# A change to a kernel

A Trainium2 kernel in Tile. Each change is traced through the code before it is run; then its result is given, and at the end why.

## The inputs

From the reference program:

~~~python
D_MODEL = 2048
BATCH = 1
SEQ = 256
DEPTH = 2
W_CONV = D_MODEL // 2
HEAD_DIM = 64
N_Q_HEADS = (D_MODEL // 2) // HEAD_DIM
N_KV_HEADS = N_Q_HEADS // 4
GQA_GROUP = N_Q_HEADS // N_KV_HEADS
W_ATT = N_Q_HEADS * HEAD_DIM
W_KV = N_KV_HEADS * HEAD_DIM
W_MIX = W_CONV + W_ATT
IN_SPLITS = [W_CONV, W_CONV, W_CONV, W_ATT, W_KV, W_KV, W_ATT]
W_IN = sum(IN_SPLITS)
CONV_WIDTH = 31
CONV_PAD = CONV_WIDTH // 2
WINDOW = 128
BLK = 128
NUM_BUCKETS = 32
MAX_DISTANCE = 128
PLE_DIM = 256
EPS = 1e-6
NEG = -1e30
DEPTH_2 = 1
D_MIX = D_MODEL
RWKV_HEAD = 64
RWKV_WIDTH = D_MIX // 2
RWKV_HEADS = RWKV_WIDTH // RWKV_HEAD
DECAY_LORA = 64
AAA_LORA = 64
GATE_LORA = 160
GN_EPS = 64e-5
QK_NOPE = 128
QK_ROPE = 64
V_HEAD = 128
MLA_WIDTH = D_MIX - RWKV_WIDTH
MLA_HEADS = MLA_WIDTH // V_HEAD
Q_LORA = 512
KV_LORA = 512
ROPE_THETA = 10000.0
Q_BLOCK = 128
D_FF = 5632
CONV_W = 3
NORM_EPS = 1e-6
NEG_INF = -1e30
D_IN = sum(IN_SPLITS_2)
_drawn_inputs = setup_inputs
def setup_inputs(seed=0):
    out = dict(first_inputs(seed))
    for name, value in second_inputs(seed + 1).items():
        if name != "x":
            out[name + "_2"] = value
    return out
def setup_inputs(seed=0):
    import zlib
    import numpy as np
    out = dict(_drawn_inputs(seed))
    spreads = {}
    factors = {'norm_g': 4.811,
     'conv_b': 3.686,
     'cln_g': 6.134,
     'cln_b': 7.198,
     'sink': 8.0,
     'pe_g': 3.612,
     'rwkv_w2_2': 32.399,
     'rwkv_k_k_2': 15.575,
     'rwkv_gn_w_2': 11.149,
     'rwkv_gn_b_2': 31.183,
     'mla_q_norm_g_2': 8.0,
     'mla_kv_norm_g_2': 5.586,
     'ffn_conv_b_2': 19.193,
     'rwkv_k_a_2': 3.38,
     'ffn_norm_g_2': 5.172}
    for name, (base, spread) in spreads.items():
        noise = np.random.default_rng([zlib.crc32(name.encode()), seed]).standard_normal(out[name].shape)
        drawn = base * np.exp(spread * noise) if base else spread * noise
        out[name] = jnp.asarray(drawn.astype(out[name].dtype))
    for name, factor in factors.items():
        out[name] = (out[name] * factor).astype(out[name].dtype)
    return out
~~~

## The kernel

This version passes the check below. Parts that the changes do not touch are left out, as marked.

~~~python
from contextlib import ExitStack
import numpy as np
import concourse.bass as bass
import concourse.tile as tile
from concourse import mybir
F32 = mybir.dt.float32
F32R = mybir.dt.float32r
I32 = mybir.dt.int32
AF = mybir.ActivationFunctionType
ALU = mybir.AluOpType
PSUM = bass.MemoryType.PSUM
DRAM = bass.MemoryType.DRAM
D = 2048
KD = D // 128
SEQ = 256
EPS = 1e-6
NEG = -1e30
NREL = 511
def _const_block():
    p = np.arange(128)
    f = np.arange(128)
    t = np.arange(64)
# ... lines 23 to 49 left out
_CB = _const_block()
# ... lines 51 to 54 left out
def _const_array():
    return np.ascontiguousarray(np.concatenate([v.astype(np.float32) for v in _CB.values()], axis=1))
def _bucket_onehot():
# ... lines 58 to 70 left out
    return oh
def bc(ap, n):
    p, x = ap.shape
    return ap.unsqueeze(1).to_broadcast([p, n, x])
class Split:
    def __init__(self, slots):
        self.slots = [t[:].rearrange("p (k u) c -> p k u c", u=2) for t in slots]
    def _part(self, k, n, u):
        t = self.slots[k // 4]
        return t[:, k % 4, u, :] if n is None else t[:, k % 4 : k % 4 + n, u, :]
    def hi(self, k, n=None):
        return self._part(k, n, 0)
    def lo(self, k, n=None):
        return self._part(k, n, 1)
    def both(self, k):
        return self.slots[k // 4][:, k % 4]
class Kern:
    HP, RP = 1200, 6000
    def __init__(self, ctx, tc, A, out, dbg=None):
        self.ctx, self.tc, self.nc, self.A, self.out, self.dbg = ctx, tc, tc.nc, A, out, dbg
        pool = lambda name, bufs, **kw: ctx.enter_context(tc.tile_pool(name=name, bufs=bufs, **kw))
        self.cp = pool("cp", 1)
        self.xs = pool("xs", 8)
        self.wr = pool("wr", 4)
        self.wp = pool("wp", 3)
        self.dr = pool("dr", 1, space=DRAM)
        self.uid = 0
        self.vcols = {}
    def nm(self, s):
        self.uid += 1
        return f"{s}_{self.uid}"
    def psum(self, kind, shape, name):
        if self.ph == "b":
            kind = "m" if kind == "tr" else kind
            n = 2 if kind == "p" else 1
        else:
            n = 1 if kind == "o" else 2
        return self.ps.tile(shape, F32, tag=kind, bufs=n, name=self.nm(name))
    def behind(self, ins, other):
        self.tc.add_manual_dep(ins.ins, other.ins.name,
                               mybir.DependencyInfo(mybir.DependencyClass.NoSync, mybir.DependencyReason.DATA), reason="order")
    def dump(self, name, ap):
        if self.dbg and name in self.dbg:
            self.nc.sync.dma_start(self.dbg[name], ap)
    def dump_h(self, name):
        if self.dbg and name in self.dbg:
            for u in range(2):
                self.nc.sync.dma_start(self.dbg[name][:, 8 * u : 8 * u + 8, :], self.hT[u][:])
    def load_consts(self):
        nc, A = self.nc, self.A
        c = self.cp.tile([128, 256], F32, name="cblk")
        self.ident, self.ones = c[:, 0:128], c[:, 128:256]
        self.c = {"ident": self.ident, "ones": self.ones}
        with self.tc.high_priority(offset=20000):
            nc.sync.dma_start(self.ident, A["c_blk"][:, 0:128])
        nc.gpsimd.memset(self.ones, 1.0)
    def vec_cols(self, key, rows, pool=None, eng=None):
# ... lines 128 to 130 left out
        st = self.wk.tile([128, 128], F32, tag="vst", bufs=2, name=self.nm("vst"))
# ... lines 132 to 139 left out
        ps = self.psum("tr", [128, 512], "vps")
        nc.tensor.transpose(ps[:, :n], st[:n, :], self.ident[:n, :n])
        cols = (pool or self.cp).tile([128, n], F32, name=f"vc_{key}")
# ... lines 143 to 149 left out
    def rsqrt(self, in_ap, scale, eps, tag, pool=None, op1=ALU.add):
# ... lines 151 to 153 left out
        t = lambda s: self.w1.tile([p, n], F32, tag=f"rs{s}_{n}" + ("g" if tag == "rkg" else ""), name=self.nm("rs"))
        x, t1 = t("x"), t("t")
        y = pool.tile([p, n], F32, tag=tag, name=self.nm(tag))
# ... lines 157 to 160 left out
        for _ in range(3):
# ... lines 162 to 165 left out
    def rs_cols(self, acc, scale, eps, tag, mul=None, pool=None, halve=True):
        nc = self.nc
        pc = self.psum("m" if self.ph == "b" else "o", [128, 2], "pc")
        n = acc.shape[1]
        if n == 2 and halve:
            n = 1
            nc.vector.tensor_tensor(acc[:, 0, :], acc[:, 0, :], acc[:, 1, :], ALU.add)
        for b in range(2):
            for t in range(n):
                nc.tensor.matmul(pc[:, b : b + 1], lhsT=acc[:, t, b * 128 : b * 128 + 128], rhs=self.ones[:, 0:1],
                                 start=(t == 0), stop=(t == n - 1))
        src = pc[:]
        if mul is not None:
            m = self.wk.tile([128, 2], F32, tag="rcm", name=self.nm("rcm"))
            nc.vector.tensor_tensor(m[:], pc[:], mul, ALU.mult)
            nc.vector.tensor_tensor(m[:], m[:], mul, ALU.mult)
            src = m[:]
        return self.rsqrt(src, scale, eps, tag, pool=pool)
    def bcast(self, rc, tag, pool=None, out=None):
        nc = self.nc
        if self.ph == "b":
            rx = self.wk.tile([128, 2, 128], F32, tag="ko", name=self.nm("rbx"))
        else:
            rx = self.w1.tile([128, 2, 128], F32, tag="rbx", name=self.nm("rbx"))
        nc.vector.tensor_copy(rx[:], rc.unsqueeze(2).to_broadcast([128, 2, 128]))
        pt = self.psum("tr", [128, 2, 128], "rbp")
        for b in range(2):
            nc.tensor.transpose(pt[:, b, :], rx[:, b, :], self.ident)
        r = out or (pool or self.wk).tile([128, SEQ], F32, tag=tag, name=self.nm(tag))
        nc.scalar.copy(r[:], pt[:].rearrange("p b c -> p (b c)"))
        return r
    def slot(self, dt, name):
        return self.xs.tile([128, 8, SEQ], dt, tag="x8", name=self.nm(name))
    def new_split(self, n=4):
        return Split([self.slot(F32R, "xs") for _ in range(n)])
    @staticmethod
    def at(T, k, n=None):
        t = T[k // 8]
        return t[:, k % 8, :] if n is None else t[:, k % 8 : k % 8 + n, :]
    def split_pair(self, S, kt, src):
        nc = self.nc
        h, l = S.hi(kt, 2), S.lo(kt, 2)
        nc.scalar.copy(h, src)
        nc.vector.tensor_tensor(l, src, h.bitcast(F32), ALU.subtract)
    def split_scaled(self, S, kt, src, g):
        nc = self.nc
        h, l = S.hi(kt), S.lo(kt)
        nc.scalar.activation(h, src, AF.Copy, scale=g)
        nc.vector.scalar_tensor_tensor(l, src, g, h.bitcast(F32), ALU.mult, ALU.subtract)
    def wsplit(self, src, shape):
        nc = self.nc
        hi = self.wp.tile(shape, F32R, tag="whi", name=self.nm("whi"))
        lo = self.wp.tile(shape, F32R, tag="wlo", name=self.nm("wlo"))
        nc.scalar.copy(hi[:], src)
        self.lo = nc.vector.tensor_tensor(lo[:], src, hi[:].bitcast(F32), ALU.subtract)
        return hi, lo
    def chunks(self, w, row0, kts, c0, nt, pieces=None):
        nc = self.nc
        raws = []
        for b in range(0, len(kts), 4):
            ks = kts[b : b + 4]
            hp = self.tc.high_priority(offset=self.early.pop(0) if self.early else self.HP)
            hp.__enter__()
            assert ks == list(range(ks[0], ks[0] + len(ks)))
            r = self.wr.tile([128, 4, 256], F32, tag="wraw", name=self.nm("wraw"))
            o = 0
            for p0, n in pieces or [(c0, nt * 128)]:
                src = w[row0 + ks[0] * 128 : row0 + (ks[-1] + 1) * 128, p0 : p0 + n]
                nc.sync.dma_start(r[:, : len(ks), o : o + n], src.rearrange("(k p) c -> p k c", p=128))
                o += n
            raws.append((r, ks))
            hp.__exit__(None, None, None)
        return raws
    def lin(self, w, row0, kts, c0, S, nt=2, tokens=False):
        nc = self.nc
        ps = self.pl.tile([128, 2, SEQ], F32, tag="lin", name=self.nm("lin"))
        first, last = (0, kts[0]), (nt - 1, kts[-1])
        for r, ks in self.chunks(w, row0, kts, c0, nt):
            n = len(ks)
            with self.tc.high_priority(offset=self.HP):
                hi, lo = self.wsplit(r[:, :n, : nt * 128], [128, n, nt * 128])
            if ks[0] == kts[0]:
                self.lo0 = self.lo
            for i, k in enumerate(ks):
                for t in range(nt):
                    ts = slice(t * 128, t * 128 + 128)
                    h, l, xh_, xl_ = hi[:, i, ts], lo[:, i, ts], S.hi(k), S.lo(k)
                    if tokens:
                        h, l, xh_, xl_ = xh_[:, ts], xl_[:, ts], hi[:, i, :], lo[:, i, :]
                    nc.tensor.matmul(ps[:, t, :], lhsT=h, rhs=xh_, start=((t, k) == first), stop=False)
                    nc.tensor.matmul(ps[:, t, :], lhsT=h, rhs=xl_, start=False, stop=False)
                    nc.tensor.matmul(ps[:, t, :], lhsT=l, rhs=xh_, start=False, stop=((t, k) == last))
        return ps
    def wide(self, w, row0, kts, c0, S, nt=2, pieces=None):
        nc = self.nc
        if self.ph == "c":
            whole = self.ps.tile([128, 2, 2, SEQ], F32, tag="pair", bufs=3, name=self.nm("lin"))
            ps, halves = [whole[:, t] for t in range(nt)], [whole[:]]
        else:
            ps = [self.pl.tile([128, 2, SEQ], F32, tag="lin", name=self.nm("lin"))[:] for _ in range(nt)]
            halves = [p.unsqueeze(1) for p in ps]
        for r, ks in self.chunks(w, row0, kts, c0, nt, pieces):
            n = len(ks)
            with self.tc.high_priority(offset=self.HP):
                hi, lo = self.wsplit(r[:, :n, : nt * 128], [128, n, nt * 128])
            for t in range(nt):
                ts = slice(t * 128, t * 128 + 128)
                for i, k in enumerate(ks):
                    nc.tensor.matmul(ps[t].rearrange("p u c -> p (u c)"), lhsT=hi[:, i, ts], rhs=S.both(k).rearrange("p u c -> p (u c)"),
                                     start=(k == kts[0]), stop=False)
                    nc.tensor.matmul(ps[t][:, 0, :], lhsT=lo[:, i, ts], rhs=S.hi(k), start=False, stop=(k == kts[-1]))
        return halves
    def fold(self, out, halves):
        t = 0
        for p in halves:
            o = out[:, t : t + p.shape[1], :]
            self.nc.scalar.copy(o, p[:, :, 1, :])
            self.nc.vector.tensor_tensor(o, o, p[:, :, 0, :], ALU.add)
            t += p.shape[1]
    def stat_new(self):
        if self.ph == "b":
            return {"n": 0, "acc": self.sqt()}
        return {"n": 0, "acc": self.wk.tile([128, 2, SEQ], F32, tag="acc", bufs=self.accb, name=self.nm("acc"))}
    def sqt(self):
        if self.ph == "b":
            return self.wk.tile([128, 2, SEQ], F32, tag="ko", name=self.nm("sq"))
        return self.w1.tile([128, 2, SEQ], F32, tag="sq", name=self.nm("sq"))
    def stat_add(self, st, src, scale_cols=None):
        nc = self.nc
        first = st["n"] == 0
        st["n"] += 1
        dst = st["acc"] if first else self.sqt()
        if scale_cols is None:
            nc.scalar.activation(dst[:], src, AF.Square)
        else:
            for t in range(2):
                nc.scalar.activation(dst[:, t, :], src[:, t, :], AF.Square, scale=scale_cols[t])
        if not first:
            nc.vector.tensor_tensor(st["acc"][:], st["acc"][:], dst[:], ALU.add)
    def load_x(self):
        nc, A = self.nc, self.A
        self.hT = [self.w1.tile([128, 8, SEQ], F32, name=f"hT{u}") for u in range(2)]
        x = A["x"][0]
        S = self.new_split()
# ... lines 310 to 312 left out
        sums = self.wk.tile([128, 2, 4], F32, tag="xsum", bufs=1, name="xsum")
# ... lines 314 to 331 left out
        for half, xr in enumerate(xrs):
            for b in range(2):
                sq = self.w1.tile([128, 2, SEQ], F32, tag="sq", name=self.nm("sq"))
                ins = nc.scalar.activation(sq[:].rearrange("p a c -> p (a c)"), xr[:, b, :], AF.Square, accum_out=sums[:, b, half : half + 1])
                self.behind(ins, last)
        rc = self.wk.tile([128, 2], F32, tag="rcm", name="rc0")
# ... lines 338 to 340 left out
    def bias_table(self):
        nc, A = self.nc, self.A
        rb = self.w1.tile([33, 16], F32, tag="rb", name="rb")
        oh = self.w1.tile([33, NREL], F32, tag="sq", name="oh")
# ... lines 345 to 347 left out
        ps = self.psum("o", [16, NREL], "bps")
        nc.tensor.matmul(ps[:], lhsT=rb[:], rhs=oh[:], start=True, stop=True)
        F = self.w1.tile([16, NREL], F32, tag="sq", name="bF")
        nc.vector.tensor_copy(F[:], ps[:])
        self.btab = self.dr.tile([16, 128, NREL], F32, name="btab")
        self.bF = F
    def bias_write(self, j, other):
        hs = slice(4 * j, 4 * j + 4)
        ins = self.nc.scalar.dma_start(self.btab[hs], self.bF[hs].unsqueeze(1).to_broadcast([4, 128, NREL]))
        self.behind(ins, other)
    def bias_src(self, h):
        flat = self.btab[h].rearrange("a b -> (a b)")
        n = 128 * (NREL - 1)
        return flat[127 : 127 + n].rearrange("(q c) -> q c", c=NREL - 1)[:, :384]
    def silu_pair(self, ps, r2, tag, bufs=2):
        nc = self.nc
        z = self.wk.tile([128, 2, SEQ], F32, tag=tag, bufs=bufs, name=self.nm("z"))
        nc.vector.tensor_tensor(z[:], ps[:], r2, ALU.mult)
        nc.scalar.activation(z[:], z[:], AF.Silu)
        return z
    def gated(self, pv, pg, r2, other):
        nc = self.nc
        sg = self.w1.tile([128, 2, SEQ], F32, tag="sg", name=self.nm("sg"))
        ap = self.wk.tile([128, 2, SEQ + 30], F32, tag="apad", bufs=4, name=self.nm("apad"))
        nc.gpsimd.memset(ap[:, :, 0:15], 0.0)
        nc.gpsimd.memset(ap[:, :, SEQ + 15 : SEQ + 30], 0.0)
        cur = ap[:, :, 15 : 15 + SEQ]
# ... lines 375 to 381 left out
    def layer1(self, i, S, st):
        nc, A = self.nc, self.A
        w_in = A["w_in"][i]
        kall = list(range(KD))
# ... lines 386 to 391 left out
        cy = self.w1.tile([128, 8, SEQ], F32, tag="cy", name=self.nm("cy"))
        apads = []
        ps = []
# ... lines 395 to 406 left out
        V = self.v1[i]
        pk = self.lin(w_in, 0, kall, 4096, S)
        kT = self.w1.tile([128, 2, SEQ], F32, tag="sg", name=self.nm("kT"))
# ... lines 410 to 418 left out
        vd = self.w1.tile([128, 2, 4, 64], F32, tag="vd", name=self.nm("vd"))
        for b in range(2):
            nc.scalar.activation(vd[:, b].rearrange("p j c -> p (j c)"), pv[:, b, :], AF.Copy, scale=rc[:, b : b + 1])
        Y = self.new_split()
        tail = None
        for j in range(4):
            pq = self.lin(w_in, 0, kall, 3072 + j * 256, S)
            q = self.wk.tile([128, 2, SEQ], F32, tag="q", name=self.nm("q"))
            nc.vector.scalar_tensor_tensor(q[:], pq[:], 0.125, r2, ALU.mult, ALU.mult)
            qs = self.wk.tile([128, 4, SEQ], F32R, tag="qs", name=self.nm("qs"))
# ... lines 429 to 434 left out
            gz = self.wk.tile([128, 2, SEQ], F32, tag="gz", name=self.nm("gz"))
# ... lines 436 to 438 left out
            if j == 2:
                E = self.embed_new(i)
# ... lines 441 to 453 left out
        acc = self.wk.tile([128, 2, SEQ], F32, tag="acc", bufs=self.accb, name=self.nm("lnacc"))
        for c in range(0, 8, 2):
# ... lines 456 to 459 left out
            else:
                sq = self.w1.tile([128, 2, SEQ], F32, tag="sq", name=self.nm("sq"))
# ... lines 462 to 484 left out
        X = self.new_split()
# ... lines 486 to 492 left out
        N = self.new_split()
        st2 = self.stat_new()
        gn = self.ng[i + 1]
        for j in range(8):
            ps = self.lin(A["w_pg"][i], 0, kall, j * 256, X)
            sg = self.w1.tile([128, 2, SEQ], F32, tag="sg", name=self.nm("sg"))
            nc.scalar.activation(sg[:], ps[:], AF.Sigmoid)
            e = self.wk.tile([128, 2, SEQ], F32, tag="q", name=self.nm("e"))
# ... lines 501 to 513 left out
    def attend1(self, i, j, q, vd, gz, Y):
        nc = self.nc
        sk = self.sink[i][:, 4 * j : 4 * j + 4]
        mx = self.wk.tile([128, 4, 2], F32, tag="mx", name=self.nm("mx"))
        den = self.wk.tile([128, 4, 2], F32, tag="den", name=self.nm("den"))
        ex = self.wk.tile([128, 4, 2], F32, tag="ex", name=self.nm("ex"))
        s4 = []
        for g in range(4):
            h = 4 * j + g
            bt = self.wk.tile([128, 384], F32, tag="bt", name=self.nm("bt"))
# ... lines 524 to 529 left out
            s = self.wk.tile([128, 2, SEQ], F32, tag="s", bufs=4, name=self.nm("s"))
# ... lines 531 to 545 left out
        for g in range(4):
# ... lines 547 to 551 left out
            pT = self.wk.tile([128, 2, SEQ], F32, tag="pT", name=self.nm("pT"))
# ... lines 553 to 557 left out
        on = self.wk.tile([128, 2, 4, 64], F32, tag="pT", name=self.nm("on"))
# ... lines 559 to 567 left out
    def embed_new(self, i):
        nc, A = self.nc, self.A
        pr = self.w1.tile([128, 2, 256], F32, tag="pr", name=self.nm("pr"))
        nc.gpsimd.dma_start(pr[:], A["p"][i, 0].rearrange("(b p) c -> p b c", p=128))
        ps = self.psum("tr", [128, 2, SEQ], "ppt")
        for t in range(2):
            for b in range(2):
                nc.tensor.transpose(ps[:, t, b * 128 : b * 128 + 128], pr[:, b, t * 128 : t * 128 + 128], self.ident)
        P = self.w1.tile([128, 4, SEQ], F32R, tag="pp", name=self.nm("pp"))
        nc.scalar.copy(P[:, 0:2, :], ps[:])
        nc.vector.tensor_tensor(P[:, 2:4, :], ps[:], P[:, 0:2, :].bitcast(F32), ALU.subtract)
        return {"P": P, "st": self.stat_new(), "tab": self.dr.tile([128, KD, SEQ], F32, name=f"etab{i}")}
    def embed_part(self, i, q, E):
        nc, P = self.nc, E["P"]
        r = self.rawk(self.A["w_pe"][i], q * 512, 512, 0, 2)
        hi, lo = self.wsplit(r[:], [128, 2, 512])
        for j in (2 * q, 2 * q + 1):
            pe = self.pl.tile([128, 2, SEQ], F32, tag="lin", name=self.nm("lin"))
            for t in range(2):
                o = (j % 2) * 256 + t * 128
                self.mm3(pe[:, t, :], [(hi[:, k, o : o + 128], lo[:, k, o : o + 128], P[:, k, :], P[:, 2 + k, :]) for k in range(2)])
            ev = self.wk.tile([128, 2, SEQ], F32, tag="q", name=self.nm("ev"))
            self.stat_add(E["st"], pe[:])
            for t in range(2):
                nc.scalar.activation(ev[:, t, :], pe[:, t, :], AF.Copy, scale=self.v1[i]["pe_g"][:, 2 * j + t : 2 * j + t + 1])
            nc.gpsimd.dma_start(E["tab"][:, 2 * j : 2 * j + 2, :], ev[:])
    def embed_scale(self, E):
        return self.bcast(self.rs_cols(E["st"]["acc"], 1.0 / D, EPS, "rc")[:], "re", pool=self.w1)
    def shift_pair(self, ps, m, out):
        nc = self.nc
        n = len(ps)
        pp = self.wk.tile([128, 2, SEQ + 1], F32, tag="pp", bufs=1, name=self.nm("pp"))
        nc.gpsimd.memset(pp[:, :, 0:1], 0.0)
        cur = pp[:, :n, 1 : SEQ + 1]
        self.fold(cur, ps)
        nc.vector.tensor_tensor(cur, cur, bc(self.rr[:], n), ALU.mult)
        for t in range(n):
            nc.scalar.activation(out[t], pp[:, t, 1 : SEQ + 1], AF.Copy, scale=self.omu[:, m + t : m + t + 1])
            nc.vector.scalar_tensor_tensor(out[t], pp[:, t, 0:SEQ], self.mu[:, m + t : m + t + 1], out[t], ALU.mult, ALU.add)
    def t2(self, name, tag="t2"):
        return self.wk.tile([128, 2, SEQ], F32, tag=tag, bufs={"t2": 3, "kk": 1, "OT": 3}[tag], name=self.nm(name))
    def mixers(self, upto):
        nc, A = self.nc, self.A
        w = A["w_in_2"][0]
        kall = list(range(KD))
        X = self.X2
        v2 = lambda ap: ap.rearrange("(k p) -> k p", p=128)
        o1 = CB["dup"][0]
        cb = self.w1.tile([128, o1 - 256], F32, name="cblk2")
# ... lines 617 to 620 left out
        self.kdr = [self.dr.tile([128, 3, 2, SEQ], F32, name=f"kdr{G}") for G in range(4)]
        self.ydr = self.dr.tile([128, 8, SEQ], F32, name="ydr")
        va = self.vb
        omka = self.cp.tile([128, 8], F32, name="omka")
        nc.vector.tensor_scalar(omka[:], va["ka"], -1.0, 1.0, ALU.mult, ALU.add)
        self.omka = omka
        self.mu = self.vcols["c"][:, 0:27]
        self.omu = self.w1.tile([128, 27], F32, name="omu")
        nc.vector.tensor_scalar(self.omu[:], self.mu, -1.0, 1.0, ALU.mult, ALU.add)
        ps = self.wide(w, 0, kall, 3072, X)
        hw = self.sqt()
        self.hwz = self.w1.tile([128, SEQ], F32, name="hwz")
        self.hg = self.w1.tile([128, 2, SEQ], F32, name="hg")
        self.shift_pair(ps, 24, [hw[:, 0, :], hw[:, 1, :]])
        nc.scalar.activation(self.hwz[0:64, :], hw[0:64, 0, :], AF.Tanh)
        nc.scalar.copy(self.hwz[64:128, :], hw[64:128, 0, :])
        nc.scalar.activation(self.hg[:, 0, :], hw[:, 1, :], AF.Sigmoid)
        ps = self.wide(w, 0, kall, None, X, nt=1, pieces=[(3296, 64), (4384, 64)])
        kpe = self.wk.tile([128, SEQ], F32, tag="r", bufs=1, name="kpe")
        self.shift_pair(ps, 26, [kpe[:]])
        nc.gpsimd.memset(self.hg[0:32, 1, :], 0.0)
        nc.scalar.activation(self.hg[32:64, 1, :], kpe[32:64, :], AF.Sigmoid)
        self.make_sets()
        for G in range(4):
            if G == 3:
                self.mla_inputs(w, X)
            if G == 0:
                self.mla_tables(kpe)
            self.rkv_lin(G, w, X)
            with self.tc.high_priority(offset=self.RP):
                P = self.rwkv_prepare(G)
# ... lines 652 to 658 left out
        self.mla_s = self.slot(F32, "mla"), self.slot(F32, "mla")
        Ym = self.new_split(2)
        rf = self.wk.tile([128, SEQ], F32, tag="r", bufs=1, name="rf")
        self.bcast(self.rfc[:], None, out=rf)
        for hp in range(4):
            self.mla_pair(hp, cq, ck, Ym)
        wo = A["w_out_2"][0]
        Yr = self.new_split(2)
        h2 = [self.slot(F32, "h2") for _ in range(2)]
        for u in range(2):
# ... lines 669 to 672 left out
        def load_y(G):
            yt = self.sqt()
            nc.gpsimd.dma_start(yt[:], self.ydr[:, 2 * G : 2 * G + 2, :])
            self.split_pair(Yr, 2 * G, yt[:])
        for G in range(3):
            load_y(G)
        for j in range(8):
            ps = self.wide(wo, 0, list(range(6)), j * 256, Yr)
            hh = self.at(h2, 2 * j, 2)
            for t in range(2):
                for u in range(2):
                    nc.vector.tensor_tensor(hh[:, t, :], hh[:, t, :], ps[t][:, 0, u, :], ALU.add)
        for j in range(8):
            ps = self.wide(wo, 1024, list(range(8)), j * 256, Ym)
            hh = self.at(h2, 2 * j, 2)
            for t in range(2):
                for u in range(2):
                    nc.vector.tensor_tensor(hh[:, t, :], hh[:, t, :], ps[t][:, 0, u, :], ALU.add)
# ... lines 691 to 694 left out
        self.x2 = self.dr.tile([128, KD, SEQ], F32, name="x2")
        self.XF = self.new_split()
        stx = self.stat_new()
        for j in range(8):
            ps = self.lin(wo, 0, [6, 7], j * 256, Yr)
            hh = self.at(h2, 2 * j, 2)
            nc.vector.tensor_tensor(hh, hh, ps[:], ALU.add)
            nc.gpsimd.dma_start(self.x2[:, 2 * j : 2 * j + 2, :], hh)
            for t in range(2):
                self.split_scaled(self.XF, 2 * j + t, hh[:, t, :], vf["fg"][:, 2 * j + t : 2 * j + t + 1])
            self.stat_add(stx, hh)
        if self.dbg and "x2" in self.dbg:
            nc.sync.dma_start(self.dbg["x2"], self.x2[:])
        self.rxc = self.rs_cols(stx["acc"], 1.0 / D, EPS, "rxc", pool=self.cp)
        self.rx = self.bcast(self.rxc[:], "rx", pool=self.cp)
    def mla_inputs(self, w, X):
        nc = self.nc
        cq, ck = Split([self.slot(F32R, "cq")]), Split([self.slot(F32R, "ck")])
        for dst, c0, g, rn in ((cq, 3360, "qg", "rq"), (ck, 3872, "kg", "rkv")):
            st = self.stat_new()
            for j in range(2):
                ps = self.wide(w, 0, list(range(KD)), c0 + 256 * j, X)
                y = self.t2("cy", "OT")
                self.fold(y, ps)
                self.stat_add(st, y[:])
                for t in range(2):
                    c = 2 * j + t
                    self.split_scaled(dst, c, y[:, t, :], self.vb[g][:, c : c + 1])
# ... lines 723 to 725 left out
            if rn == "rq":
                self.rq = q
            else:
                self.rkv, self.rkvc = q, rc
        self.cqk = cq, ck
    def head_scale(self, sq, scale, eps, op1, kind, tag):
# ... lines 732 to 739 left out
        pb = self.psum(kind, [128, 2, SEQ], "pb")
        rx = self.t2("rx", tag)[:].rearrange("p b (t h c) -> p b t h c", t=2, h=2)
        nc.vector.tensor_copy(rx, rv.unsqueeze(4).to_broadcast([128, 2, 2, 2, 64]))
        for t in range(2):
            for b in range(2):
# ... lines 745 to 747 left out
    def rkv_lin(self, G, w, X):
        nc, V = self.nc, self.vb
        for u, c0 in enumerate((1024, 0, 2048)):
            ps = self.wide(w, 0, list(range(KD)), c0 + G * 256, X)
            m0 = c0 // 128 + 2 * G
            o = self.wk.tile([128, 2, SEQ], F32, tag="ko", name=self.nm("ko"))
            self.shift_pair(ps, m0, [o[:, 0, :], o[:, 1, :]])
            nc.gpsimd.dma_start(self.kdr[G][:, u], o[:])
    def rwkv_prepare(self, G):
        nc, A, V = self.nc, self.A, self.vb
        C = float(np.exp(-0.5))
        col = lambda key, t: V[key][:, 2 * G + t : 2 * G + t + 1]
# ... lines 760 to 762 left out
        krv = [self.wk.tile([128, 2, SEQ], F32, tag=t, bufs=1, name=self.nm(t)) for t in ("k_", "r_", "v_")]
# ... lines 764 to 766 left out
        la = self.wk.tile([128, 256], F32, tag="la", bufs=1, name=self.nm("la"))
# ... lines 768 to 772 left out
        sg, cum = (self.wk.tile([128, 2, SEQ], F32, tag="cum", name=self.nm("cum")) for _ in range(2))
# ... lines 774 to 776 left out
        for t in range(2):
            nc.tensor.matmul(pa_[:, t, :], lhsT=la[64:128, t * 128 : t * 128 + 128], rhs=self.hwz[64:128, :], start=True, stop=True)
        sa = self.t2("sa")
        for t in range(2):
            last = nc.scalar.activation(sa[:, t, :], pa_[:, t, :], AF.Sigmoid, bias=col("a0", t))
        for t in range(2):
            nc.vector.tensor_tensor_scan(cum[:, t, :], self.again[:], sg[:, t, :], 0.0, ALU.mult, ALU.add)
        e1 = self.wk.tile([128, 8, 65], F32, tag="e1", bufs=1, name=self.nm("e1"))
        nc.gpsimd.memset(e1[:, :, 0:1], 1.0)
        self.behind(nc.scalar.activation(e1[:, :, 1:65], pck(cum[:]), AF.Exp, scale=-C), last)
        pd = self.wk.tile([64, 16, 1], F32, tag="pd", name=self.nm("pd"))
# ... lines 788 to 798 left out
        AR = self.wk.tile([128, 8, 2, 64], F32, tag="AR", bufs=1, name=self.nm("AR"))
# ... lines 800 to 808 left out
        AB = pck(cum[:])
        XOc = self.wk.tile([128, 8, 32], F32, tag="XOc", name=self.nm("XOc"))
# ... lines 811 to 830 left out
        bv = self.wk.tile([128, 2, SEQ], F32, tag="bv", name=self.nm("bv"))
# ... lines 832 to 844 left out
        for X, dst, p0 in ((vt, RV, 64), (kk[:], L3, 0), (kt, L3, 64)):
# ... lines 846 to 853 left out
    def heads(X, p0):
        return X[p0 : p0 + 64].rearrange("p (c u h) t -> p h u c t", c=4, u=2)
    def masked(self, out, ps, h):
        n = ps.shape[2]
        m = self.c["m_both"][64 * h : 64 * h + 64, 0:n].unsqueeze(1).to_broadcast([64, 4, n])
        self.nc.vector.tensor_tensor(out, ps, m, ALU.mult)
    def tri_inverse(self, G, AB):
        nc = self.nc
        xd = self.dr.tile([32, 32, 32], F32, tag=f"xd{G}", name=self.nm("xd"))
        td = self.dr.tile([32, 8, 4, 32], F32, tag=f"td{G}", name=self.nm("td"))
        small = lambda s, tag="tri": self.wk.tile([128, 8, 32], F32, tag=tag, name=self.nm(s))
# ... lines 865 to 867 left out
        L = self.wk.tile([128, 768], F32, tag="L", bufs=1, name=self.nm("L"))
# ... lines 869 to 888 left out
    def rwkv_chunks(self, G, P):
# ... lines 890 to 894 left out
        XO = self.xo
# ... lines 896 to 914 left out
        Y = self.t2("Y", "OT")[:].rearrange("p b (a v) -> p b a v", v=64)
        small = lambda tag, p=64, **kw: self.wk.tile([p, 4, 64], F32, tag=tag, name=self.nm(tag), **kw)
        for c in range(4):
# ... lines 918 to 923 left out
            R = small("ch", 128, bufs=1)
# ... lines 925 to 939 left out
            if c < 3:
# ... lines 941 to 946 left out
                if c < 2:
                    SP = small("SP", bufs=1)
# ... lines 949 to 952 left out
        mean = self.wk.tile([128, 8], F32, tag="gm", name=self.nm("gm"))
# ... lines 954 to 958 left out
        var = self.wk.tile([128, 8], F32, tag="gm", name=self.nm("gm"))
# ... lines 960 to 967 left out
        OT = sq
# ... lines 969 to 971 left out
        ga = self.wk.tile([128, 2, 256], F32, tag="ga", bufs=1, name=self.nm("ga"))
# ... lines 973 to 981 left out
    def make_sets(self):
        nc = self.nc
        big = lambda name, n=64: self.w1.tile([128, 16, n], F32, name=name)[:]
        fl = lambda t: t[:].rearrange("p a c -> p (a c)")
        a, b = fl(self.slot(F32, "big")), fl(self.slot(F32, "big")).rearrange("p (u e t) -> p u e t", u=2, t=64)
        self.sets = [a.rearrange("p (e t) -> p e t", t=128), b[:, 0], b[:, 1], big("tx0")], \
                    [big("l1", 128), big("l3"), big("rv"), big("tx1")]
        self.xo = self.w1.tile([128, 2, 8, 32], F32, name="xo")
        self.bd = self.w1.tile([128, 8, 128], F32, name="bd")
        nc.gpsimd.memset(self.bd[:], 0.0)
        for x in self.sets:
            nc.gpsimd.memset(x[3][96:128, :, 0:32], 0.0)
        self.again = self.w1.tile([128, SEQ], F32, name="again")
        self.nc.gpsimd.memset(self.again[:], 1.0)
        self.nc.gpsimd.memset(self.again[:].rearrange("p (c t) -> p c t", t=64)[:, :, 0:1], 0.0)
    def rope_tables(self):
        nc, A = self.nc, self.A
        sl = self.w1.tile([128, 4, SEQ], F32, name="rope")
        t1, t2 = (self.wk.tile([128, 2, SEQ], F32, tag="ko", name=self.nm("ko")) for _ in range(2))
# ... lines 1001 to 1006 left out
        for u, q, add in ((0, 0.25, float(np.pi / 2)), (1, 0.0, 0.0)):
# ... lines 1008 to 1021 left out
    def rawk(self, w, c0, n, k0, nk):
        r = self.wr.tile([128, nk, n], F32, tag="wraw", name=self.nm("wraw"))
        self.nc.sync.dma_start(r[:], w[k0 * 128 : (k0 + nk) * 128, c0 : c0 + n].rearrange("(k p) c -> p k c", p=128))
        return r
    def mm3(self, ps, parts):
        nc = self.nc
        n = len(parts)
        for i, (lh, ll, rh, rl) in enumerate(parts):
            nc.tensor.matmul(ps, lhsT=lh, rhs=rh, start=(i == 0), stop=False)
            nc.tensor.matmul(ps, lhsT=lh, rhs=rl, start=False, stop=False)
            nc.tensor.matmul(ps, lhsT=ll, rhs=rh, start=False, stop=(i == n - 1))
    def mla_tables(self, kpe):
# ... lines 1034 to 1037 left out
        t1, tk = (self.wk.tile([128, 2, SEQ], F32, tag="ko", name=self.nm("ko")) for _ in range(2))
# ... lines 1039 to 1052 left out
    def mla_pair(self, hp, cq, ck, Y):
# ... lines 1054 to 1060 left out
        raws = [self.rawk(wq, hp * 384, 384, k0, 2)[:].rearrange("p k (h c) -> p k h c", h=2) for k0 in (0, 2)]
        def part(c0, n):
            out = []
            for r in raws:
                hi, lo = self.wsplit(r[:, :, :, c0 : c0 + n], [128, 2, 2, n])
                out += [(hi[:, k], lo[:, k]) for k in range(2)]
            return out
        ps = self.pl.tile([128, 2, SEQ], F32, tag="lin", name=self.nm("lin"))
        W = part(0, 128)
# ... lines 1070 to 1072 left out
        W = part(128, 64)
        ps = self.pl.tile([128, 2, SEQ], F32, tag="lin", name=self.nm("lin"))
        both = lambda ap: ap.rearrange("p h c -> p (h c)")
# ... lines 1076 to 1082 left out
        W = []
# ... lines 1084 to 1087 left out
        ps = self.pl.tile([128, 2, SEQ], F32, tag="lin", name=self.nm("lin"))
# ... lines 1089 to 1092 left out
        ps = self.pl.tile([128, 2, SEQ], F32, tag="lin", name=self.nm("lin"))
# ... lines 1094 to 1100 left out
        for h in range(2):
# ... lines 1102 to 1104 left out
            st = self.wk.tile([128, 4], F32, tag="mst", name=self.nm("mst"))
# ... lines 1106 to 1134 left out
    def ffn(self):
        nc, A = self.nc, self.A
        kall = list(range(KD))
# ... lines 1138 to 1145 left out
        self.og = self.w1.tile([128, D], F32, name="og")
        nc.gpsimd.dma_start(self.og[:], A["final_norm_g_2"].unsqueeze(0).to_broadcast([128, D]))
        self.ht = [self.w1.tile([128, D], F32, name=f"ht{b}") for b in range(2)]
        for j in range(KD // 2):
            xt = self.wk.tile([128, 2, SEQ], F32, tag="xt", name=self.nm("xt"))
# ... lines 1151 to 1157 left out
        self.ssq = self.w1.tile([128, 2, 5], F32, name="ssq")
        t0 = 0
        for part, nt in enumerate((16, 14, 14)):
            Z = self.new_split()
            for j in range(0, nt, 2):
                c = t0 + j
                pg = self.wide(wg, 0, kall, c * 128, self.XF)
                gp = self.wk.tile([128, 2, SEQ + 2], F32, tag="gp", name=self.nm("gp"))
# ... lines 1166 to 1168 left out
                y = self.wk.tile([128, 2, SEQ], F32, tag="fy", name=self.nm("fy"))
# ... lines 1170 to 1174 left out
                sg = self.wk.tile([128, 2, SEQ], F32, tag="fs", name=self.nm("fs"))
# ... lines 1176 to 1181 left out
            t0 += nt
    def down_mm(self, ps, Z, k, b, hi, lo, nt):
        nc = self.nc
        ts = slice(b * 128, b * 128 + 128)
        zh, zl = Z.hi(k)[:, ts], Z.lo(k)[:, ts]
        nc.tensor.matmul(ps, lhsT=zh, rhs=hi, start=(k == 0), stop=False)
        nc.tensor.matmul(ps, lhsT=zh, rhs=lo, start=False, stop=False)
        nc.tensor.matmul(ps, lhsT=zl, rhs=hi, start=False, stop=(k == nt - 1))
    def down_add(self, b, c0, n, ps, q):
        nc = self.nc
        h = self.ht[b][:, c0 : c0 + n]
        nc.vector.scalar_tensor_tensor(h, ps, self.rxc[:, b : b + 1], h, ALU.mult, ALU.add)
        if q is not None:
            junk = self.wk.tile([128, 512], F32, tag="junk", name=self.nm("junk"))
            nc.scalar.activation(junk[:, :n], h, AF.Square, accum_out=self.ssq[:, b, q : q + 1])
    def down(self, w, t0, nt, Z, last):
        nc = self.nc
        for q, (c0, n) in enumerate([(0, 512), (512, 512), (1024, 512), (1536, 256 if last else 512)]):
            if last and q == 2:
                W = self.new_split()
# ... lines 1202 to 1205 left out
            pk = self.ps.tile([128, 2, 512], F32, tag="pair", bufs=3, name=self.nm("dn"))
# ... lines 1207 to 1223 left out
        c0 = D - 256
        for b in range(2):
            ps = self.ps.tile([128, 512], F32, tag="tr", name=self.nm("dn"))
# ... lines 1227 to 1229 left out
            ss = self.wk.tile([128, 1], F32, tag="ss", name=self.nm("ss"))
# ... lines 1231 to 1242 left out
    def phase(self, name):
        st = ExitStack()
        self.ph = name
        self.accb = 1 if name == "b" else 2
        self.wk = st.enter_context(self.tc.tile_pool(name="wk" + name, bufs=2))
        self.w1 = st.enter_context(self.tc.tile_pool(name="w1" + name, bufs=1))
        self.ps = st.enter_context(self.tc.tile_pool(name="ps" + name, bufs=2, space=PSUM))
        if name != "c":
            self.pl = st.enter_context(self.tc.tile_pool(name="pl" + name, bufs=3, space=PSUM))
        return st
    def run(self, upto=99):
        self.load_consts()
        with self.phase("a"):
            if self.block1(upto):
                return
        with self.phase("b"):
            self.mixers(upto)
        if upto == 2:
            return
        with self.phase("c"):
            self.ffn()
    def vectors(self, i):
        nc, A = self.nc, self.A
        v2 = lambda ap: ap.rearrange("(k p) -> k p", p=128)
        def conv_cols(c4):
            res = self.vec_cols(f"cw{i}{c4}", [(str(c), A["conv_w"][i][:, c * 128 : c * 128 + 128])
                                               for c in range(4 * c4, 4 * c4 + 4)], pool=self.w1)
            return [res[str(c)] for c in range(4 * c4, 4 * c4 + 4)]
        cw = conv_cols(0)
        if i == 0:
# ... lines 1273 to 1278 left out
            fa = self.cp.tile([128, KD], F32, name="fa")
            nc.vector.tensor_tensor(fa[:], a["fg"], a["ag"], ALU.mult)
            self.ng = [None, a["g1"], fa[:]]
            for l in range(2):
                V = {"pe_g": a[f"pe{l}"], "conv_b": a[f"cb{l}"], "cln_g": (a["lg0"], b["lg1"])[l], "cln_b": b[f"lb{l}"]}
                self.v1.append(V)
                sk = self.cp.tile([128, 16], F32, name=f"sink{l}")
# ... lines 1286 to 1300 left out
    def block1(self, upto):
        nc = self.nc
        self.v1, self.sink = [], []
        self.ks = [self.w1.tile([128, 4, SEQ], F32R, name=f"k{u}") for u in "hl"]
        S, st = self.load_x()
        self.hdr = self.dr.tile([128, KD, SEQ], F32, name="hdr")
# ... lines 1307 to 1314 left out
        self.rrc = self.cp.tile([128, 2], F32, name="rrc")
        nc.vector.tensor_tensor(self.rrc[:], rac[:], rfc[:], ALU.mult)
        self.rr = self.bcast(self.rrc[:], "rr", pool=self.cp)
        self.X2 = S
        self.rfc = rfc
CONSTS = {"c_blk": _const_array, "c_onehot": _bucket_onehot}
_INS = ["x", "p", "norm_g", "w_in", "conv_w", "conv_b", "cln_g", "cln_b", "sink", "rel_bias", "w_out", "w_pe", "pe_g",
# ... lines 1322 to 1325 left out
def kernel(**inputs):
# ... lines 1327 to 1334 left out
    for key, a in arrays.items():
        A[key[3:-5]] = nc.dram_tensor(key, a.shape, mybir.dt.from_np(a.dtype), kind="ExternalInput").ap()
    out = nc.dram_tensor("out_0_dram", (1, SEQ, D), F32, kind="ExternalOutput").ap()
# ... lines 1338 to 1342 left out
~~~

## The check

Each version is built for the chip and then run in the instruction-level simulator with its race detector on. The run must end, and the outputs must be finite and agree with the reference within bounds. A version can fail by a data race, a semaphore race, a deadlock, NaN or inf, wrong values, a read of memory that it has not written, or a refusal by the build. The simulator fills memory that was never written with NaN and refuses most reads of bytes that still belong to an earlier tile. Tile gives a tile its slot at its first write; tiles of one tag take their slots in the order in which the code first writes them, while other ready work may be reordered; a deadlock over slots is found when the kernel is built.

## Change 1, to the kernel above

~~~diff
--- before.py
+++ after.py
@@ -236,11 +236,11 @@
             raws.append((r, ks))
             hp.__exit__(None, None, None)
         return raws
-    def lin(self, w, row0, kts, c0, S, nt=2, tokens=False):
+    def lin(self, w, row0, kts, c0, S, nt=2, tokens=False, pieces=None):
         nc = self.nc
         ps = self.pl.tile([128, 2, SEQ], F32, tag="lin", name=self.nm("lin"))
         first, last = (0, kts[0]), (nt - 1, kts[-1])
-        for r, ks in self.chunks(w, row0, kts, c0, nt):
+        for r, ks in self.chunks(w, row0, kts, c0, nt, pieces):
             n = len(ks)
             with self.tc.high_priority(offset=self.HP):
                 hi, lo = self.wsplit(r[:, :n, : nt * 128], [128, n, nt * 128])
@@ -258,6 +258,8 @@
         return ps
     def wide(self, w, row0, kts, c0, S, nt=2, pieces=None):
         nc = self.nc
+        if self.ph != "c":
+            return [self.lin(w, row0, kts, c0, S, nt, pieces=pieces)]
         if self.ph == "c":
             whole = self.ps.tile([128, 2, 2, SEQ], F32, tag="pair", bufs=3, name=self.nm("lin"))
             ps, halves = [whole[:, t] for t in range(nt)], [whole[:]]
@@ -277,6 +279,9 @@
         return halves
     def fold(self, out, halves):
         t = 0
+        if self.ph != "c":
+            self.nc.scalar.copy(out, halves[0][:, : out.shape[1], :])
+            return
         for p in halves:
             o = out[:, t : t + p.shape[1], :]
             self.nc.scalar.copy(o, p[:, :, 1, :])
@@ -679,15 +684,11 @@
         for j in range(8):
             ps = self.wide(wo, 0, list(range(6)), j * 256, Yr)
             hh = self.at(h2, 2 * j, 2)
-            for t in range(2):
-                for u in range(2):
-                    nc.vector.tensor_tensor(hh[:, t, :], hh[:, t, :], ps[t][:, 0, u, :], ALU.add)
+            nc.vector.tensor_tensor(hh, hh, ps[0][:], ALU.add)
         for j in range(8):
             ps = self.wide(wo, 1024, list(range(8)), j * 256, Ym)
             hh = self.at(h2, 2 * j, 2)
-            for t in range(2):
-                for u in range(2):
-                    nc.vector.tensor_tensor(hh[:, t, :], hh[:, t, :], ps[t][:, 0, u, :], ALU.add)
+            nc.vector.tensor_tensor(hh, hh, ps[0][:], ALU.add)
         load_y(3)
         if self.dbg and "y2" in self.dbg:
             pass
~~~

### Trace

1. The diff, hunk by hunk.
 - `lin` gains `pieces=None` and hands it to `self.chunks(w, row0, kts, c0, nt, pieces)`. This touches the `wraw` tiles and the DRAM columns that are read.
 - `wide` returns `[self.lin(w, row0, kts, c0, S, nt, pieces=pieces)]` outside phase "c". The PSUM tag is `lin` (pool `pl`, 3 bufs), and the returned list changes.
 - `fold` outside phase "c" becomes one `scalar.copy(out, halves[0][:, : out.shape[1], :])` and a return.
 - In `mixers`, the two output projections add `ps[0][:]` into `hh` once per `j`, instead of four adds.

2. Hunk 1, `pieces`. Existing callers of `lin` leave it None, and `chunks` then uses `[(c0, nt * 128)]` as before. The only printed call with pieces is `pieces=[(3296, 64), (4384, 64)]`, `nt=1`, `c0=None`. There `o` runs 0, 64, 128, so columns 0..127 of `r` are filled, and `wsplit` reads `r[:, :n, :128]`. Every byte read has been written. `c0` is never used arithmetically when pieces are given. This closes.

3. Hunk 2, the accumulation inside `lin`. The tile is `[128, 2, SEQ]` fp32: 2*256*4 = 2048 bytes, one bank. Could the missing `start` for t=1 spoil the sum?
 - With kts = 0..15 and nt=2, `first` is (0, 0) and `last` is (1, 15). The first matmul, at t=0, k=0, has `start=True`.
 - The Trainium skill's PSUM page says that such a matmul clears the written bits of the whole bank over its quadrants, and that a later matmul without the flag overwrites where the bit is clear.
 - At k=0, t=1 the first product lands on columns 256..511 with bits clear, so it overwrites; the next two add. At k=8 both halves add. At k=15 the last t=1 product carries `stop`.
 - With nt=1, first is (0, 0) and last is (0, 15); only `ps[:, 0, :]` is written.
 The three products hi*hi, hi*lo and lo*hi match the terms that the old form summed from two halves. The arithmetic closes.

4. PSUM slots. The old `wide` in phase "b" took nt `lin` tiles per call, against 3 bufs; the new one takes one. Demand on the tag falls, so no new wait for a slot appears there. This closes.

5. The shape of the returned list. Before, `ps = [... for _ in range(nt)]` and `halves = [p.unsqueeze(1) for p in ps]` gave a list of length nt. Now the list always has length 1, holding one tile with both column blocks in dim 1. Which users depend on the length? The printed users in phase "b" are `shift_pair`, `fold` from `mla_inputs`, and the two projections.

6. `shift_pair` is not in the diff. It begins `n = len(ps)`. The first call is in `mixers`:
 `ps = self.wide(w, 0, kall, 3072, X)`, nt=2, then `self.shift_pair(ps, 24, [hw[:, 0, :], hw[:, 1, :]])`.
 - Old: n = 2. New: n = 1.
 - `cur = pp[:, :n, 1 : SEQ + 1]` has shape [128, 1, 256].
 - `fold(cur, ps)` copies `halves[0][:, :1, :]`, which is block t=0 only.
 - `bc(self.rr[:], n)` is [128, 1, 256], which agrees.
 - `for t in range(n)` runs t=0 only, writing `out[0]`, that is `hw[:, 0, :]`.
 `out[1]`, that is `hw[:, 1, :]`, gets no write from this call.

7. Does anything else write `hw[:, 1, :]` before it is read? `hw = self.sqt()` takes a fresh tile of tag `ko` from `wkb`. Between there and the reads, the printed lines only allocate `hwz` and `hg` and call `shift_pair`. The readers follow:
 - `nc.scalar.activation(self.hwz[0:64, :], hw[0:64, 0, :], AF.Tanh)`: written half.
 - `nc.scalar.copy(self.hwz[64:128, :], hw[64:128, 0, :])`: written half.
 - `nc.scalar.activation(self.hg[:, 0, :], hw[:, 1, :], AF.Sigmoid)`: reads 256 fp32 per partition that this tile never received.
 The bytes are either NaN filler or the remains of an earlier owner of that space, such as a phase "a" tile. No left-out line lies between the allocation and this read, so the suspicion stands on every schedule.

8. The same fault in `rkv_lin`. For G=0, u=0, c0=1024: `ps` has length 1, `o` is a new `ko` tile, and `shift_pair(ps, m0, [o[:, 0, :], o[:, 1, :]])` fills only `o[:, 0, :]`. Then `nc.gpsimd.dma_start(self.kdr[G][:, u], o[:])` reads both halves. For G=2, u=1 and for G=3, u=2 the count is identical: 12 calls, each with an unwritten half. These come later than the `hw` read.

9. The `kpe` call, nt=1, `out = [kpe[:]]`. Here n = 1 is the correct count; `fold` copies `ps[:, :1, :]`, which `lin` wrote. This one is sound.

10. `fold` from `mla_inputs`: `y = self.t2("cy", "OT")`, `self.fold(y, ps)`. `out.shape[1]` is 2, and `rs_cols` likewise takes `acc.shape[1]` of a tile. Data coverage is full: `halves[0][:, :2, :]` holds both blocks. `scalar.copy(out, ...)` now receives the tile `y` itself, where the old code passed a slice of it. The printed engine calls pass slices, so whether the builder accepts a bare tile is not settled by these lines; it would be a refusal at build if not. ScalarE reading PSUM and writing SBUF is legal by the PSUM page of the Trainium skill.

11. The projections. `ps[0][:]` is [128, 2, 256] and `hh = self.at(h2, 2 * j, 2)` is [128, 2, 256]. The first pass uses kts 0..5, in chunks of 4 and 2; `Yr` has two slots, and k=5 uses slot 1. The second uses kts 0..7 from row 1024. One PSUM input per vector add is legal. j=0, j=4 and j=7 address h2 rows 0, 8 and 14 in the right halves. This closes.

12. Phase "c" keeps its old path: `self.ph != "c"` is false there for both new branches.

13. Weighing. The unwritten `hw[:, 1, :]` read at the Sigmoid is certain and early in phase "b"; the `o[:]` stores repeat it. If a value were let through, NaN or stale data would follow, but the read itself comes first. The bare tile in `fold` is only a possible build refusal. The forecast is that this version fails on a read of memory that its tile never received.

Verdict before the run: it reads memory that it has not written, or goes out of bounds (chance of passing: 3 in 100).

### Result

The version read memory that it had not written, or went out of bounds.

~~~text
RuntimeError: Attempt to read data for sbuf tensor sq_1542_12303 (id: 1348) accessed memory that's potentially conflicting with
  - xsum_98 (line 318, 
~~~

## Trying a fix

Steps 6 and 7 hold: `sq_1542` fits the tile `hw`, named "sq" by `sqt`, and `xsum_98` with line 318 is the phase "a" tile in the same bytes; the cut ends there. The count must come from `out`. The bare tile of step 10 is sliced too.

~~~diff
--- before.py
+++ after.py
@@ -281,5 +281,6 @@
         t = 0
         if self.ph != "c":
-            self.nc.scalar.copy(out, halves[0][:, : out.shape[1], :])
+            n = out.shape[1]
+            self.nc.scalar.copy(out[:, 0:n, :], halves[0][:, 0:n, :])
             return
         for p in halves:
@@ -601,5 +602,5 @@
     def shift_pair(self, ps, m, out):
         nc = self.nc
-        n = len(ps)
+        n = len(out)
         pp = self.wk.tile([128, 2, SEQ + 1], F32, tag="pp", bufs=1, name=self.nm("pp"))
         nc.gpsimd.memset(pp[:, :, 0:1], 0.0)
~~~

With `n = len(out)` the count is 2 for `hw` and all 12 `ko` tiles, and 1 for `kpe`, so every half read is written and `lin` has filled each block copied. `fold` now passes a slice, as the old code did. No tile is added and the `lin` tag is asked for less. What remains is a left-out user of the list or of `self.lo0`, which `wide` now also sets, and a small rounding change. A pass is likely. Chance of passing: 87 in 100.

The patched version passed the check.

The pass confirms that counting from `out` closes the unwritten half; it was not run on a chip. The patch cures the fault and gives up no part of the change and no overlap. The slice in `fold` had no run of its own, so nothing proves that it was needed. The printed lines show no other count taken from the length of that list. The non-"c" `else` branch of `wide` is now dead code.

## Why change 1 failed

The rule is the check's own: most reads of bytes that still belong to an earlier tile, through a new tile that never wrote them, are refused, and this one was. Before the change, `wide` outside phase "c" returned one entry per column block, so `len(ps)` equalled the number of output slices. A chip would be harmed too (not run): by the code, half of `hg` and half of each `kdr` store would come from stale bytes.

The trace in hindsight. Steps 6 and 7 decided it, and both hold. The count of 12 calls in step 8 recounts as 4 groups times 3 inputs, and step 3's bank of 2048 bytes holds. Step 7 left open whether the bytes would be filler or an earlier owner's; the message settles it as an earlier owner's. Step 10's doubt about the bare tile `y` in `fold` did not stop the build, since the simulator was reached; the patched version passes a slice there, so its pass adds nothing on that point.

To carry over. When a change alters the length of a returned list, check every consumer that derives a loop count from `len` of it, including functions outside the diff, and ask which output slices then go unwritten.
